# A change to a kernel

A Trainium2 kernel in Tile. Each change is traced through the code before it is run; then its result is given, and at the end why.

## The inputs

From the reference program:

~~~python
D_MODEL = 1024
BATCH = 1
SEQ = 1024
DEPTH = 2
CTX_LEN = 256
GRID_W = 64
Q_BLOCK = 128
ROPE_THETA = 10000.0
NORM_EPS = 1e-6
N_MIXERS = 2
GQA_HEADS = 16
GQA_KV_HEADS = 4
GQA_GROUP = GQA_HEADS // GQA_KV_HEADS
GQA_HEAD_DIM = 64
GQA_WIDTH = GQA_HEADS * GQA_HEAD_DIM
GQA_KV_WIDTH = GQA_KV_HEADS * GQA_HEAD_DIM
GQA_IN_COLS = 2 * GQA_KV_WIDTH + 2 * GQA_WIDTH
GQA_CTX_COLS = 2 * GQA_KV_WIDTH
MLA_HEADS = 16
MLA_NOPE = 64
MLA_ROPE = 32
MLA_V = 64
MLA_Q_LORA = 384
MLA_KV_LORA = 256
MLA_WIDTH = MLA_HEADS * MLA_V
MLA_CTX_COLS = MLA_KV_LORA + MLA_ROPE
MLA_IN_COLS = MLA_CTX_COLS + MLA_Q_LORA + MLA_WIDTH
kernel_name = "hybrid_gqa_mla_diffusion_block"
_drawn_inputs = setup_inputs
def setup_inputs(seed: int = 0) -> dict:
    key = jax.random.key(seed)
    ks = jax.random.split(key, 24)
    D = D_MODEL
    return {
        "x": _normal(ks[0], (BATCH, SEQ, D), 1.0),
        "c": _normal(ks[1], (BATCH, D), 1.0),
        "ctx": _normal(ks[2], (BATCH, CTX_LEN, D), 1.0),
        "c_ctx": _normal(ks[3], (D,), 1.0),
        "l0_w_mod": _normal(ks[4], (D, 3 * D), 0.5 * D ** -0.5),
        "l0_b_mod": _normal(ks[5], (3 * D,), 0.01),
        "l0_norm": _gain(ks[6], D),
        "l0_w_in": _normal(ks[7], (D, GQA_IN_COLS), D ** -0.5),
        "l0_q_norm": _gain(ks[8], GQA_HEAD_DIM),
        "l0_k_norm": _gain(ks[9], GQA_HEAD_DIM),
        "l0_w_out": _normal(ks[10], (GQA_WIDTH, D), GQA_WIDTH ** -0.5),
        "l1_w_mod": _normal(ks[11], (D, 3 * D), 0.5 * D ** -0.5),
        "l1_b_mod": _normal(ks[12], (3 * D,), 0.01),
        "l1_norm": _gain(ks[13], D),
        "l1_w_in": _normal(ks[14], (D, MLA_IN_COLS), D ** -0.5),
        "l1_kv_a_norm": _gain(ks[15], MLA_KV_LORA),
        "l1_w_kv_b": _normal(ks[16], (MLA_KV_LORA, MLA_HEADS * (MLA_NOPE + MLA_V)), MLA_KV_LORA ** -0.5),
        "l1_q_a_norm": _gain(ks[17], MLA_Q_LORA),
        "l1_w_q_b": _normal(ks[18], (MLA_Q_LORA, MLA_HEADS * (MLA_NOPE + MLA_ROPE)), MLA_Q_LORA ** -0.5),
        "l1_q_norm": _gain(ks[19], MLA_NOPE + MLA_ROPE),
        "l1_k_nope_norm": _gain(ks[20], MLA_NOPE),
        "l1_k_rope_norm": _gain(ks[21], MLA_ROPE),
        "l1_w_out": _normal(ks[22], (MLA_WIDTH, D), MLA_WIDTH ** -0.5),
    }
def setup_inputs(seed=0):
    import zlib
    import numpy as np
    out = dict(_drawn_inputs(seed))
    spreads = {}
    factors = {'ctx': 8.0,
     'c_ctx': 3.369,
     'l0_b_mod': 8.0,
     'l0_norm': 8.0,
     'l0_q_norm': 8.0,
     'l0_k_norm': 8.0,
     'l1_b_mod': 8.0,
     'l1_norm': 8.0,
     'l1_kv_a_norm': 8.0,
     'l1_q_a_norm': 8.0,
     'l1_w_q_b': 4.025,
     'l1_q_norm': 8.0,
     'l1_k_nope_norm': 8.0,
     'l1_k_rope_norm': 21.726}
    for name, (base, spread) in spreads.items():
        noise = np.random.default_rng([zlib.crc32(name.encode()), seed]).standard_normal(out[name].shape)
        drawn = base * np.exp(spread * noise) if base else spread * noise
        out[name] = __import__('jax').numpy.asarray(drawn.astype(out[name].dtype))
    for name, factor in factors.items():
        out[name] = (out[name] * factor).astype(out[name].dtype)
    return out
~~~

## The kernel

This version passes the check below. Parts that the changes do not touch are left out, as marked.

~~~python
from contextlib import ExitStack
import numpy as np
import concourse.bass as bass
import concourse.tile as tile
from concourse import mybir
from concourse.masks import make_identity
from concourse._compat import with_exitstack
F32 = mybir.dt.float32
F32R = mybir.dt.float32r
BF16 = mybir.dt.bfloat16
AF = mybir.ActivationFunctionType
ALU = mybir.AluOpType
AX = mybir.AxisListType
PSUM = bass.MemoryType.PSUM
DRAM = bass.MemoryType.DRAM
P = 128
D = 1024
KT = D // P
NL = 1024
NC = 256
NT = NL + NC
TL = NL // P
TT = NT // P
EPS = 1e-6
def raw(ap):
    return ap.bitcast(F32)
@with_exitstack
def hybrid_kernel(ctx: ExitStack, tc: tile.TileContext, ins: dict, out: bass.AP):
    nc = tc.nc
    pe, act, dve, pool, sp = nc.tensor, nc.scalar, nc.vector, nc.gpsimd, nc.sync
# ... lines 31 to 33 left out
    dram = ctx.enter_context(tc.tile_pool(name="dram", bufs=1, space=DRAM))
    ring = ctx.enter_context(tc.tile_pool(name="ring", bufs=2))
    rawp = ctx.enter_context(tc.tile_pool(name="raw", bufs=3))
# ... lines 37 to 45 left out
    q0h = dram.tile([8, P, NT], F32, name="q0h")
    q0l = dram.tile([8, P, NT], F32, name="q0l")
    k0h = dram.tile([2, P, NT], F32, name="k0h")
    k0l = dram.tile([2, P, NT], F32, name="k0l")
# ... lines 50 to 56 left out
    vd = [dram.tile([n, TT, P, 256], F32, name=f"vd{n}") for n in (1, 4)]
# ... lines 58 to 60 left out
        return tc.manual_schedule(engines={engine})
# ... lines 62 to 64 left out
    def mm3(ps, lh, ll, rh, rl, ks, first=True, last=True, between=None):
# ... lines 66 to 72 left out
    def staged(items, *stages):
        items = list(items)
        held = {}
        for t in range(len(items) + len(stages) - 1):
            for j, stage in enumerate(stages):
                i = t - j
                if 0 <= i < len(items):
                    held[i] = stage(items[i], held.get(i))
    def later(item, held):
        return held
    def rstd_of(small, ss, n, tag):
# ... lines 84 to 86 left out
        rs = small.tile([P, w], F32, name=tag + "_rs", tag=tag + "_rs")
# ... lines 88 to 90 left out
        a = ring.tile([P, 4096], dtype, name="wa", tag="wa")
# ... lines 92 to 94 left out
    def sub_any(lo, a, b, share):
        lo_turn[0] += 1
        eng = dve if share and lo_turn[0] % share == 0 else pool
        eng.tensor_sub(lo, a, b)
    def load_weight(w, kt, c0, cols, share=2, slot=None, todo=None):
        a, b = slot or ring_pair()
        wh = a[:, : kt * cols].rearrange("p (k n) -> p k n", n=cols)
        wl = b[:, : kt * cols].rearrange("p (k n) -> p k n", n=cols)
        src = w[:, c0:c0 + cols].rearrange("(k p) n -> p k n", p=P)
        wid = min(cols, 1024)
        step = max(1, 1024 // cols)
        for k in range(0, kt, step):
            for c in range(0, cols, wid):
                n = min(step, kt - k)
                def piece(k=k, n=n, c=c):
                    r = rawp.tile([P, 1024], F32, name="wraw", tag="wraw")
                    rv = r[:, : n * wid].rearrange("p (k n) -> p k n", n=wid)
                    ks, cs = slice(k, k + n), slice(c, c + wid)
                    sp.dma_start(rv, src[:, ks, cs])
                    for j in range(n):
                        act.copy(wh[:, k + j, cs], rv[:, j, :])
                        sub_any(wl[:, k + j, cs], rv[:, j, :], raw(wh[:, k + j, cs]), share)
                if todo is None:
                    piece()
                else:
                    todo.append(piece)
        return wh, wl
# ... lines 122 to 145 left out
    def mod_sections(which, pool_of, bufs, rowp, ps_mod, ps_tp, lag):
        plan = {}
        at_step = 0
        for l, sec, half in which:
            st = {}
            w = ins[f"l{l}_w_mod"]
            cs = slice(half * 512, half * 512 + 512)
            for k in range(KT):
# ... lines 154 to 158 left out
                if k % 4 == 3:
                    def mult(ks=range(k - 3, k + 1), st=st):
# ... lines 161 to 169 left out
            def end(st=st, l=l, sec=sec, half=half, cs=cs):
                if sec == 2:
                    brow = rowp.tile([P, 512], F32, name="modbrow", tag="w512")[:2, :]
                    for r in range(2):
                        sp.dma_start(brow[r:r + 1, :],
                                     ins[f"l{l}_b_mod"][2 * D + cs.start:2 * D + cs.stop].rearrange("(o n) -> o n", o=1))
                    pg = ps_tp.tile([P, 512], F32, name="tp", tag="tp")[:2, :]
                    pe.matmul(pg, lhsT=fold, rhs=st["row"], start=True, stop=True)
                    dve.tensor_add(brow, pg, brow)
                    sp.dma_start(gated[l][:, cs], brow)
                    return
                t = ps_tp.tile([P, 512], F32, name="tp", tag="tp")
                for k in range(KT // 2):
                    pe.matmul(t[:, 2 * k:2 * k + 2], lhsT=st["row"][:, k * P:(k + 1) * P], rhs=fold, start=True, stop=True)
                tv = t[:, :KT].rearrange("p (k j) -> p k j", j=2)
                k0 = 4 * half
                ks = slice(k0, k0 + 4)
                bias = colsT[:, l, 8 * sec + k0:8 * sec + k0 + 4].unsqueeze(2).broadcast_to([P, 4, 2])
                if sec == 0:
                    dve.tensor_tensor(Bv[l][:, ks, :], tv, bias, op=ALU.add)
                else:
                    nw = colsT[:, l, 24 + k0:24 + k0 + 4].unsqueeze(2).broadcast_to([P, 4, 2])
                    s1 = const.tile([P, 4, 2], F32, name="mods1", tag="mods1")
                    dve.tensor_tensor(s1, tv, bias, op=ALU.add)
                    dve.scalar_tensor_tensor(A[l][:, ks, :], s1, 1.0, nw, op0=ALU.add, op1=ALU.mult)
            last = at_step - 1 + lag
            plan.setdefault(last, []).append(rows)
            plan.setdefault(last + min(lag, 2), []).append(end)
        for t in range(max(plan) + 1):
            for fn in plan.get(t, ()):
                fn()
            yield
# ... lines 202 to 214 stand in the diff
        for k2 in k2s:
            t = ps_tp.tile([P, 512], F32, name="tp", tag="tp")
            for kk in range(2):
                for j in range(2):
                    k = 2 * k2 + kk
                    pe.transpose(t[:, kk * 256 + j * P: kk * 256 + (j + 1) * P], xs[j][:, k * P:(k + 1) * P], ident)
            h = tmpp.tile([P, 512], F32, name="hmod", tag="w512")
            for kk in range(2):
                k = 2 * k2 + kk
                dve.tensor_scalar(h[:, kk * 256:(kk + 1) * 256], t[:, kk * 256:(kk + 1) * 256],
                                  A[l][:, k, cond:cond + 1], Bv[l][:, k, cond:cond + 1], op0=ALU.mult, op1=ALU.add)
# ... lines 226 to 232 stand in the diff
        return (lambda k: hh[:, k, cs]), (lambda k: hl[:, k, cs])
    def alloc_hT(st, name, n):
        tiles = st.enter_context(tc.tile_pool(name=name, bufs=1, reuse_waits="tile"))
        return tiles.tile([P, KT, n], F32R, name="hh"), tiles.tile([P, KT, n], F32R, name="hl")
    def gate_slice(l, c, m, s0, n, w, hT, ps_mm, wk):
        hh, hl = hT[0 if s0 < NL else 1]
        hs = slice(s0 % NL, s0 % NL + n)
        ms = slice(m * P, (m + 1) * P)
        ps = ps_mm.tile([P, 512], F32, name="mm", tag="mm")
        mm3(ps[:, :n], lambda k: w[0][:, k, ms], lambda k: w[1][:, k, ms],
            lambda k: hh[:, k, hs], lambda k: hl[:, k, hs], range(KT))
        th = wk.tile([P, 512], F32, name="gth", tag="w512")
        act.activation(th[:, :n], ps[:, :n], AF.Tanh, scale=0.5)
        dve.scalar_tensor_tensor(th[:, :n], th[:, :n], 1.0, ps[:, :n], op0=ALU.add, op1=ALU.mult)
        sp.dma_start(sgd[l][4 * c + m, :, s0:s0 + n], th[:, :n])
    class Attention:
        def __init__(self, l, units, ops):
# ... lines 250 to 254 left out
            self.step = 0
# ... lines 256 to 258 left out
            self.todo = []
            self.spare = None
            self.last_lat = [u for u in units if u["kind"] == "lat"][-1]
        def open_early(self, st):
            l = self.l
            self.kp = st.enter_context(tc.tile_pool(name=f"kp{l}", bufs=self.ops["kbufs"], side="right", reuse_waits="tile"))
            self.qp = st.enter_context(tc.tile_pool(name=f"qp{l}", bufs=self.ops["qbufs"], side="right", reuse_waits="tile"))
            self.ps_m = st.enter_context(tc.tile_pool(name=f"psm{l}", bufs=1, space=PSUM, side="right", reuse_waits="tile"))
# ... lines 267 to 341 left out
            ps = self.ps_s.tile([P, 1024], F32, name="st", tag="st")
# ... lines 343 to 392 left out
        def later(self, *stages):
# ... lines 394 to 400 left out
        def finish(self, u):
# ... lines 402 to 419 left out
            cs = sm.tile([P, 8], F32, name="cs", tag="cs")
# ... lines 421 to 441 left out
            self.later((2, total_up), (4, invert), (6, spread), (8, scale), (10, store))
        def run(self, lead, ahead, extra):
            held = []
            base = self.step
            pairs = [(t, u, u["kts"][i:i + 2]) for t, u in enumerate(self.units) for i in range(0, len(u["kts"]), 2)]
            with in_order(mybir.EngineType.PE):
                for t, u, kts in pairs:
                    if kts[0] == u["kts"][0]:
                        for v in self.units[t:t + 2]:
                            self.load_v(v)
                        while self.started < min(t + 1 + ahead, len(self.units)):
                            self.start_unit()
                    self.maxima(self.step - base + 1 + lead, t + 1 + ahead)
                    self.run_deferred(self.step)
                    if len(held) == 2:
                        self.do_av(*held.pop(0))
                    self.maxima(self.step - base + 2 + lead, t + 1 + ahead)
                    held.append((u, [(kt, self.do_scores(u, kt)) for kt in kts]))
                    if extra and self.step - base >= 5:
                        extra.pop(0)()
                    self.step += 2
                for h in held:
                    self.do_av(*h)
                    self.run_deferred(self.step)
                    self.step += 2
# ... lines 467 to 472 stand in the diff
            oh = op.tile([P, KT, P], F32R, name="oh", tag="oh")
            ol = op.tile([P, KT, P], F32R, name="ol", tag="ol")
            xt = xp.tile([P, D], F32, name="xt", tag="xt")
            ys = [ps_y.tile([P, 512], F32, name="y", tag="mm") for _ in range(2)]
            return oh, ol, xt, ys
        def load_x(tt, t):
            cond = 0 if tt < TL else 1
            if cond not in gb:
                gb[cond] = gp.tile([P, D], F32, name="gb", tag="gb")
                sp.dma_start(gb[cond], gated[l][cond:cond + 1, :].broadcast_to([P, D]))
            sp.dma_start(t[2], resid(tt))
        def load_o(tt, t, ks):
            oh, ol = t[:2]
            cs = slice(tt * P, (tt + 1) * P)
            sp.dma_start(raw(ol[:, ks, :]), od[l][ks, :, cs].rearrange("k p n -> p k n"))
            act.copy(oh[:, ks, :], raw(ol[:, ks, :]))
            dve.tensor_sub(ol[:, ks, :], raw(ol[:, ks, :]), raw(oh[:, ks, :]))
        def mult(t, ks, first, last):
            oh, ol, xt, ys = t
            for n in range(2):
                wh, wl = ws[n]
                mm3(ys[n], lambda k: oh[:, k, :], lambda k: ol[:, k, :],
                    lambda k: wh[:, k, :], lambda k: wl[:, k, :], ks, first, last)
        def add(tt, t):
            oh, ol, xt, ys = t
            cond = 0 if tt < TL else 1
# ... lines 499 to 508 left out
        for tt, t in enumerate(ready):
            load_o(tt, t, slice(0, KT - 1))
        started()
        for tt, t in enumerate(ready):
            load_o(tt, t, slice(KT - 1, KT))
        for tt, t in enumerate(ready):
            load_x(tt, t)
        for t in ready:
            mult(t, range(KT - 1), True, False)
        for tt in range(together):
            mult(ready[tt], range(KT - 1, KT), False, True)
            add(tt, ready[tt])
        for tt in range(together, nt):
            t = load(tt)
            load_o(tt, t, slice(0, KT))
            load_x(tt, t)
            mult(t, range(KT), True, True)
            add(tt, t)
    w_in0 = ins["l0_w_in"]
    st0 = ExitStack()
    stP = ExitStack()
    ps_mm = stP.enter_context(tc.tile_pool(name="psmm0", bufs=3, space=PSUM, reuse_waits="tile"))
    stT = ExitStack()
    ps_tp = stT.enter_context(tc.tile_pool(name="pstp0", bufs=3, space=PSUM, reuse_waits="tile"))
    ps_mod = stT.enter_context(tc.tile_pool(name="psmod0", bufs=2, space=PSUM, reuse_waits="tile"))
    right = dict(side="right", reuse_waits="tile")
    s32 = stT.enter_context(tc.tile_pool(name="conds", bufs=1, **right)).tile([P, KT, 32], F32, name="s32")
    pool.memset(s32, 0.0)
    stR = ExitStack()
    xp = stR.enter_context(tc.tile_pool(name="xp0", bufs=4, **right))
# ... lines 539 to 553 stand in the diff
    lat = st0.enter_context(tc.tile_pool(name="hlat0", bufs=1, reuse_waits="tile"))
    hT = [(lat.tile([P, KT, NL], F32R, name="hh"), lat.tile([P, KT, NL], F32R, name="hl")), None]
    begun = {}
    with tc.tile_pool(name="modw", bufs=1, reuse_waits="tile") as mp:
        gen = mod_sections(((0, 0, 0), (0, 1, 0), (0, 0, 1), (0, 1, 1)), mp, 12, wk, ps_mod, ps_tp, 0)
        with in_order(mybir.EngineType.PE):
            cond_setup(xp, ps_tp)
            for _ in range(KT - 1):
                next(gen)
            cols_setup(xp, ps_tp)
            for _ in range(4):
                next(gen)
            load_pair(0)
            for _ in range(5):
                next(gen)
        wkv = load_weight(w_in0, KT, 0, 512)
        for _ in range(4):
            next(gen)
        modulate(0, 0, xs_all[0], hT, ps_tp, wk, 1, range(2))
        for tt in range(2):
            begun[tt] = ps_mm.tile([P, 512], F32, name="mm", tag="mm")
            proj_part(begun[tt], tt, wkv, 512, range(4), True, False)
        load_pair(1)
        modulate(0, 1, xs_all[1], hT, ps_tp, wk, 1, range(2))
        begun[2] = ps_mm.tile([P, 512], F32, name="mm", tag="mm")
        proj_part(begun[2], 2, wkv, 512, range(4), True, False)
        drain(gen)
    cxt = st0.enter_context(tc.tile_pool(name="hctx0", bufs=1, reuse_waits="tile"))
    hT[1] = (cxt.tile([P, KT, NC], F32R, name="hhc"), cxt.tile([P, KT, NC], F32R, name="hlc"))
    for pair in range(2):
        modulate(0, pair, xs_all[pair], hT, ps_tp, wk, 1, range(2, 4))
    tab = stR.enter_context(tc.tile_pool(name="tab0", bufs=1, **right))
    sg2 = stR.enter_context(tc.tile_pool(name="stg0", bufs=2, **right))
    def rope_gain(nm, tp_):
        cw = tp_.tile([P, TL, 64], F32, name=f"cw_{nm}")
        sw = tp_.tile([P, TL, 64], F32, name=f"sw_{nm}")
        w = tp_.tile([P, 64], F32, name=f"w_{nm}")
        sp.dma_start(cw, ins["rope_cos0"].rearrange("(t p) d -> p t d", p=P))
        sp.dma_start(sw, ins["rope_sin0"].rearrange("(t p) d -> p t d", p=P))
        sp.dma_start(w, ins[f"l0_{nm}_norm"].rearrange("(o d) -> o d", o=1).broadcast_to([P, 64]))
        pool.tensor_mul(cw, cw, w.unsqueeze(1).broadcast_to([P, TL, 64]))
        for h in range(2):
            for s_ in range(2):
                o_ = h * 32 + s_ * 16
                i_ = h * 32 + (1 - s_) * 16
                pool.tensor_mul(sw[:, :, o_:o_ + 16], sw[:, :, o_:o_ + 16],
                                w[:, i_:i_ + 16].unsqueeze(1).broadcast_to([P, TL, 16]))
        return cw, sw, w
    tabs = {"k": rope_gain("k", tab)}
    def head_norm(ps, nh, tt, tabset):
        cw, sw, w = tabset
        n = nh * 64
        sq = wk.tile([P, 512], F32, name="sq", tag="w512")
        act.activation(sq[:, :n], ps, AF.Square)
        ss = small.tile([P, 8], F32, name="hss", tag="hss")
# ... lines 609 to 616 stand in the diff
            p5 = ps.rearrange("p (h a s d) -> p h a s d", a=2, s=2, d=16)
            o5 = t2[:, :n].rearrange("p (h a s d) -> p h a s d", a=2, s=2, d=16)
            sv = sw[:, tt, :].rearrange("p (a s d) -> p a s d", a=2, s=2)
# ... lines 620 to 630 stand in the diff
        for j in range(npair):
            pe.transpose(tp[:, j * P:(j + 1) * P], qn[:, j * P:(j + 1) * P], ident)
        th = sg2.tile([P, 4, P], F32R, name="th", tag="th")
        tl = sg2.tile([P, 4, P], F32R, name="tl", tag="tl")
        split(th[:, :npair, :], tl[:, :npair, :], tp[:, :npair * P].rearrange("p (a n) -> p a n", n=P))
        cs = slice(tt * P, (tt + 1) * P)
        sp.dma_start(dst_h[pair0:pair0 + npair, :, cs].rearrange("a p n -> p a n"), raw(th[:, :npair, :]))
        sp.dma_start(dst_l[pair0:pair0 + npair, :, cs].rearrange("a p n -> p a n"), raw(tl[:, :npair, :]))
    def proj_tile(tt, w, cols, between=None):
        part = begun.pop(tt, None)
# ... lines 641 to 663 stand in the diff
    mods = mod_sections([(l, sec, n) for l, sec in ((0, 2), (1, 0), (1, 1), (1, 2)) for n in range(2)], mp, 8, wk,
                        ps_mod, ps_tp, 2)
# ... lines 666 to 673 stand in the diff
    drain(mods)
    wg0 = load_weight(w_in0, KT, 1536, 512)
    stR.close()
    stT.close()
    wg1 = load_weight(w_in0, KT, 2048, 512)
    def l0_load(u, at):
        kp = at.kp
        g = u["g"]
        r = slice(64 * (g % 2), 64 * (g % 2) + 64)
        lat = u["kind"] == "lat"
        if g not in at.kcache:
            KA = kp.tile([P, NT], F32R, name="KA", tag="KA")
            KB = kp.tile([65, NT], F32R, name="KB", tag="KB")
            sp.dma_start(raw(KA[0:64, :]), k0h[g // 2, r, :])
            sp.dma_start(raw(KA[64:128, :]), k0l[g // 2, r, :])
            sp.dma_start(raw(KB[0:64, :]), k0h[g // 2, r, :])
            pool.memset(raw(KB[64:65, :]), -1.0)
            at.kcache[g] = dict(KA=KA, KB=KB)
        KA, KB = at.kcache[g]["KA"], at.kcache[g]["KB"]
        qp = at.qp if at.started % 4 < 3 else at.qp2
# ... lines 694 to 701 left out
        else:
            for par in range(2):
                r = slice(64 * par, 64 * par + 64)
                cs = slice(512 * par, 512 * par + 512)
# ... lines 706 to 716 left out
    for g in range(4):
        of_g = []
        for j in range(2):
            for par in range(2):
                of_g.append(dict(kind="lat", g=g, h=4 * g + 2 * j + par, pair=2 * g + j, par=par,
                                 vg=(0, 0), vc=64 * g, kts=list(range(TT))))
        units += of_g
    ctxu = [dict(kind="ctx", g=g, vg=(0, 0), vc=64 * g, kts=[8, 9]) for g in range(4)]
    for g, pos in ((0, 4), (1, 9), (3, 18), (2, 19)):
        units.insert(pos, ctxu[g])
    def gate_path(l, c, w, hT, nt, ps_mm, wk):
        for m in range(4):
            for s0 in range(0, nt, 512):
                gate_slice(l, c, m, s0, min(512, nt - s0), w, hT, ps_mm, wk)
    at = Attention(0, units, dict(scale=0.125, load=l0_load, scores=l0_scores, kbufs=2, qbufs=3, vw=256))
    stE = ExitStack()
    with tc.tile_pool(name="wkg0a", bufs=4, **right) as wkg:
        gate_path(0, 0, wg0, hT, NT, ps_mm, wkg)
    at.open_early(stE)
    at.start_unit()
    with tc.tile_pool(name="wkg0b", bufs=2, **right) as wkg:
# ... lines 738 to 744 stand in the diff
    stP.close()
    st0.close()
    pieces = []
    wo = [load_weight(ins["l0_w_out"], KT, 512 * n, 512, 0, todo=pieces) for n in range(2)]
    stL, stLP = ExitStack(), ExitStack()
    at.open_late(stL, stLP)
    at.run(14, 3, pieces)
    stLP.close()
    stE.close()
    w_in1 = ins["l1_w_in"]
    stl, stc, stP = ExitStack(), ExitStack(), ExitStack()
    stT = ExitStack()
# ... lines 757 to 764 stand in the diff
        stO = ExitStack()
        op = stO.enter_context(tc.tile_pool(name="opp0", bufs=3, **right))
        hold = []
        hT1 = []
        def flush(upto):
            while len(hold) >= upto and hold:
                pair, xs = hold.pop(0)
                modulate(1, pair, xs, hT1, ps_tp, wk)
        xs_of = {}
        def sink0(tt, xt):
            if tt < TL:
                sp.dma_start(x1d[tt * P:(tt + 1) * P, :], xt)
            norm_rows(xt, small)
            xs_of.setdefault(tt // 2, []).append(xt)
            if tt % 2 == 0:
                flush(1)
            else:
                hold.append((tt // 2, xs_of[tt // 2]))
        def started0():
            at.flush()
            stL.close()
            hT1.append(alloc_hT(stl, "hlat1", NL))
        def resid0(tt):
            return x_in[tt * P:(tt + 1) * P, :] if tt < TL else ctx_in[(tt - TL) * P:(tt - TL + 1) * P, :]
# ... lines 789 to 831 stand in the diff
            act.activation(sq[:, :256], ps[:, :256], AF.Square, accum_out=ss[:, 0:1])
            act.activation(sq[:, 256:288], ps[:, 256:288], AF.Square, accum_out=ss[:, 1:2])
            ms = small.tile([P, 2], F32, name="kvms", tag="kvms")
            dve.tensor_scalar(ms[:, 0:1], ss[:, 0:1], 1.0 / 256, EPS, op0=ALU.mult, op1=ALU.add)
            dve.tensor_scalar(ms[:, 1:2], ss[:, 1:2], 1.0 / 32, EPS, op0=ALU.mult, op1=ALU.add)
            rs = small.tile([P, 2], F32, name="kvrs", tag="kvrs")
            pool.tensor_tensor(rs, ms, mhalf[:, :2], op=ALU.pow)
            kn = wk.tile([P, 512], F32, name="kvn", tag="w512")
            dve.scalar_tensor_tensor(kn[:, :256], ps[:, :256], rs[:, 0:1], w_kva, op0=ALU.mult, op1=ALU.mult)
            dve.scalar_tensor_tensor(kn[:, 256:288], ps[:, 256:288], rs[:, 1:2], w_kr, op0=ALU.mult, op1=ALU.mult)
            if tt < TL:
                r_ = kn[:, 256:288]
                t2 = small.tile([P, 2, 2, 8], F32, name="krt2", tag="krt2")
                rv = r_.rearrange("p (a s d) -> p a s d", a=2, s=2)
                sv = sinB[:, tt, :].rearrange("p (a s d) -> p a s d", a=2, s=2)
                for s_ in range(2):
                    pool.tensor_mul(t2[:, :, s_, :], rv[:, :, 1 - s_, :], sv[:, :, s_, :])
                t3 = small.tile([P, 32], F32, name="krt3", tag="krt3")
                pool.tensor_mul(t3, r_, cosB[:, tt, :])
                pool.tensor_add(r_, t3, t2.rearrange("p a s d -> p (a s d)"))
            return kn
        def kv_latent(tt, kn):
            cs = slice(tt * P, (tt + 1) * P)
            tp = ps_tp.tile([P, 512], F32, name="tp", tag="tp")
            for j in range(2):
                pe.transpose(tp[:, j * P:(j + 1) * P], kn[:, j * P:(j + 1) * P], ident)
# ... lines 858 to 870 left out
        def kv_expand(tt, kv):
            kvh, kvl = kv
            held, todo = [], []
            for g2 in range(2):
# ... lines 875 to 883 left out
                ss = small.tile([P, 8], F32, name="kss", tag="kss")
                dve.reduce_sum(ss, sq.rearrange("p (h d) -> p h d", d=64), axis=AX.X)
                rs = rstd_of(small, ss, 64, "kn")
                if g2:
                    scale_k(*todo[0])
                v = sg2.tile([P, 512], F32, name="v1", tag="v1")
                act.copy(v, psv)
                sp.dma_start(vd[1][2 * g2:2 * g2 + 2, tt].rearrange("g p n -> p g n"), v.rearrange("p (g n) -> p g n", g=2))
                kn = wk.tile([P, 512], F32, name="kn", tag="w512")
                held.append(kn)
                todo.append((kn, psk, rs))
            scale_k(*todo[1])
            return held
        def kv_store(tt, held):
            cs = slice(tt * P, (tt + 1) * P)
            for g2 in range(2):
                kn = held[g2]
                tp = ps_tp.tile([P, 512], F32, name="tp", tag="tp")
                for j in range(4):
                    pe.transpose(tp[:, j * P:(j + 1) * P], kn[:, j * P:(j + 1) * P], ident)
                th = sg2.tile([P, 4, P], F32R, name="th", tag="th")
                tl = sg2.tile([P, 4, P], F32R, name="tl", tag="tl")
                tv = tp.rearrange("p (a n) -> p a n", n=P)
                act.activation(th, tv, AF.Copy, scale=w_kn)
                dve.scalar_tensor_tensor(tl, tv, w_kn, raw(th), op0=ALU.mult, op1=ALU.subtract)
                sp.dma_start(k1h[4 * g2:4 * g2 + 4, :, cs].rearrange("a p n -> p a n"), raw(th))
# ... lines 910 to 915 stand in the diff
        h = u["h"]
        r = slice(64 * (h % 2), 64 * (h % 2) + 64)
        KH = kp.tile([97, NT], F32R, name="KH", tag="KH")
        KL = kp.tile([96, NT], F32R, name="KL", tag="KL")
        QH = qp.tile([97, NL], F32R, name="QH", tag="QH")
        QL = qp.tile([96, NL], F32R, name="QL", tag="QL")
        sp.dma_start(raw(KH[0:64, :]), k1h[h // 2, r, :])
        sp.dma_start(raw(KH[64:96, :]), kr1h)
        pool.memset(raw(KH[96:97, :]), -1.0)
        sp.dma_start(raw(QH[0:96, :]), q1h[h])
        sp.dma_start(raw(KL[0:64, :]), k1l[h // 2, r, :])
        sp.dma_start(raw(KL[64:96, :]), kr1l)
        sp.dma_start(raw(QL), q1l[h])
# ... lines 929 to 935 left out
    for p_ in range(8):
        for par in range(2):
            h = 2 * p_ + par
            units.append(dict(kind="lat", h=h, pair=p_, par=par, vg=(h // 4, 128 * (h // 2 % 2)), vc=64 * par,
                              kts=list(range(TT))))
    at = Attention(1, units, dict(scale=float(96 ** -0.5), load=l1_load, scores=l1_scores,
                                  kbufs=3, qbufs=3, vw=128))
    stE = ExitStack()
    with ExitStack() as st:
        wk = st.enter_context(tc.tile_pool(name="wk1c", bufs=8, **right))
        sg2 = st.enter_context(tc.tile_pool(name="stg1b", bufs=2, **right))
        latp = st.enter_context(tc.tile_pool(name="latp1b", bufs=3, **right))
        wqp = st.enter_context(tc.tile_pool(name="wqp", bufs=1, **right))
        small = st.enter_context(tc.tile_pool(name="sml1c", bufs=3, **right))
        tab = st.enter_context(tc.tile_pool(name="tab1c", bufs=1, **right))
# ... lines 951 to 961 left out
        def q_compress(tt, _):
# ... lines 963 to 966 left out
            rs = rstd_of(small, ss, 384, "qa")
            qn = wk.tile([P, 512], F32, name="qan", tag="w512")
            dve.scalar_tensor_tensor(qn[:, :384], ps[:, :384], rs, w_qa, op0=ALU.mult, op1=ALU.mult)
            return qn
        def q_latent(tt, qn):
            cs = slice(tt * P, (tt + 1) * P)
# ... lines 973 to 981 left out
        def q_fetch(tt, _):
            cs = slice(tt * P, (tt + 1) * P)
# ... lines 984 to 988 left out
        def q_expand(tt, c, w, lat):
            qah, qal = lat
            held = []
            for q4 in range(2):
                ns = slice(384 * q4, 384 * q4 + 384)
                ps = ps_mm.tile([P, 512], F32, name="mm", tag="mm")
# ... lines 995 to 1000 left out
                rs = rstd_of(small, ss, 96, "q")
                pv = ps[:, :384].rearrange("p (h d) -> p h d", d=96)
                t1 = wk.tile([P, 512], F32, name="t1", tag="w512")
                t1v = t1[:, :384].rearrange("p (h d) -> p h d", d=96)
                dve.tensor_tensor(t1v, pv, cwq[:, tt, :].unsqueeze(1).broadcast_to([P, 4, 96]), op=ALU.mult)
                t2 = small.tile([P, 4, 2, 2, 8], F32, name="qt2", tag="qt2")
# ... lines 1007 to 1015 left out
        def q_store(tt, c, held):
            cs = slice(tt * P, (tt + 1) * P)
            for q4 in range(2):
# ... lines 1019 to 1025 left out
                sp.dma_start(q1h[h0:h0 + 4, :, cs].rearrange("a p n -> p a n"), raw(th[:96]))
                sp.dma_start(q1l[h0:h0 + 4, :, cs].rearrange("a p n -> p a n"), raw(tl[:96]))
        wqb = [load_weight(ins["l1_w_q_b"], 3, 0, 768,
                           slot=[wqp.tile([P, 2304], F32R, name=n) for n in ("wqa1", "wqb1")])]
        wg = load_weight(w_in1, KT, 672, 512)
        slices = [(m, s0) for m in range(4) for s0 in (0, 512)]
# ... lines 1032 to 1035 left out
        def gate(plan):
            def fn(tt, held):
                for _ in range(plan[tt]):
                    gate_slice(1, 0, *todo_g.pop(0), 512, wg, hT, ps_mm, wk)
                return held
            return fn
        todo_g = list(slices)
        staged(range(TL), q_compress, q_latent, later, expand(0), gate((0, 0, 0, 0, 0, 1, 1, 1)), later, store(0))
        wqb.append(load_weight(ins["l1_w_q_b"], 3, 768, 768))
        wg1 = load_weight(w_in1, KT, 1184, 512)
        staged(range(TL), q_fetch, expand(1), gate((0, 1, 0, 1, 0, 1, 1, 1)), store(1))
    stQ.close()
    stT.close()
    at.open_early(stE)
    with tc.tile_pool(name="wkg1", bufs=4, **right) as wkg:
# ... lines 1051 to 1057 stand in the diff
    stP.close()
    stl.close()
    pieces = []
    wo = [load_weight(ins["l1_w_out"], KT, 512 * n, 512, 0, todo=pieces) for n in range(2)]
    stL, stLP = ExitStack(), ExitStack()
    at.open_late(stL, stLP)
    at.run(14, 2, pieces)
    stLP.close()
    stE.close()
    with ExitStack() as st:
        op = st.enter_context(tc.tile_pool(name="opp1", bufs=4, **right))
        xp = st.enter_context(tc.tile_pool(name="xpp1", bufs=3, **right))
        gp = st.enter_context(tc.tile_pool(name="gp1", bufs=1, **right))
        ps_y = st.enter_context(tc.tile_pool(name="psy1", bufs=6, **rpsum))
        def sink1(tt, xt, ns=slice(0, D)):
            sp.dma_start(out[0, tt * P:(tt + 1) * P, ns], xt[:, ns])
        def started1():
            at.flush()
            stL.close()
        out_proj(1, wo, lambda tt: x1d[tt * P:(tt + 1) * P, :], sink1, TL, op, xp, gp, ps_y, 3, started1, True)
_INS = ["x", "c", "ctx", "c_ctx", "l0_w_mod", "l0_b_mod", "l0_norm", "l0_w_in", "l0_q_norm", "l0_k_norm", "l0_w_out",
        "l1_w_mod", "l1_b_mod", "l1_norm", "l1_w_in", "l1_kv_a_norm", "l1_w_kv_b", "l1_q_a_norm", "l1_w_q_b",
        "l1_q_norm", "l1_k_nope_norm", "l1_k_rope_norm", "l1_w_out"]
# ... lines 1081 to 1106 left out
~~~

## The check

Each version is built for the chip and then run in the instruction-level simulator with its race detector on. The run must end, and the outputs must be finite and agree with the reference within bounds. A version can fail by a data race, a semaphore race, a deadlock, NaN or inf, wrong values, a read of memory that it has not written, or a refusal by the build. The simulator fills memory that was never written with NaN and refuses most reads of bytes that still belong to an earlier tile. Tile gives a tile its slot at its first write; tiles of one tag take their slots in the order in which the code first writes them, while other ready work may be reordered; a deadlock over slots is found when the kernel is built.

## Change 1, to the kernel above

~~~diff
--- before.py
+++ after.py
@@ -202,13 +202,17 @@
     def drain(gen):
         for _ in gen:
             pass
-    def norm_rows(xt, small):
+    def norm_rows(xt, small, split_end=False):
         junk = small.tile([P, D], BF16, name="junk", tag="junk", bufs=1)
         ss = small.tile([P, 1], F32, name="xss", tag="xss")
         act.activation(junk, xt, AF.Square, accum_out=ss)
         rs = rstd_of(small, ss, D, "x")
-        dve.tensor_scalar(xt, xt, rs, None, op0=ALU.mult)
-    def modulate(l, pair, xs, hT, ps_tp, tmpp, share=2, k2s=range(KT // 2)):
+        def end():
+            dve.tensor_scalar(xt, xt, rs, None, op0=ALU.mult)
+        if not split_end:
+            end()
+        return end
+    def modulate(l, pair, xs, hT, ps_tp, tmpp, share=2, k2s=range(KT // 2), rest=None):
         cond = 1 if pair == 4 else 0
         hh, hl = hT[cond]
         cs = slice(0, 256) if cond else slice(pair * 256, pair * 256 + 256)
@@ -226,7 +230,12 @@
             hv = h.rearrange("p (k n) -> p k n", k=2)
             hi = hh[:, 2 * k2:2 * k2 + 2, cs]
             act.copy(hi, hv)
-            sub_any(hl[:, 2 * k2:2 * k2 + 2, cs], hv, raw(hi), share)
+            def low(k2=k2, hv=hv, hi=hi):
+                sub_any(hl[:, 2 * k2:2 * k2 + 2, cs], hv, raw(hi), share)
+            if rest is None:
+                low()
+            else:
+                rest.append(low)
     def h_cols(hT, tt):
         hh, hl = hT[0 if tt < TL else 1]
         cs = slice((tt % TL) * P, (tt % TL + 1) * P)
@@ -467,6 +476,16 @@
             self.run_deferred(self.step)
         def flush(self):
             self.run_deferred(1 << 30)
+    def bcast(tab, name, n):
+        t = tab.tile([P, n], F32, name="bc_" + name)
+        sp.dma_start(t, ins[name].rearrange("(o d) -> o d", o=1).broadcast_to([P, n]))
+        return t
+    def rope_tables(tab):
+        cosB = tab.tile([P, TL, 32], F32, name="cosB")
+        sinB = tab.tile([P, TL, 32], F32, name="sinB")
+        sp.dma_start(cosB, ins["rope_cos1"].rearrange("(t p) d -> p t d", p=P))
+        sp.dma_start(sinB, ins["rope_sin1"].rearrange("(t p) d -> p t d", p=P))
+        return cosB, sinB
     def out_proj(l, ws, resid, sink, nt, op, xp, gp, ps_y, together, started, by_half):
         gb = {}
         def load(tt):
@@ -539,15 +558,18 @@
     wk = stR.enter_context(tc.tile_pool(name="wk0", bufs=5, **right))
     small = stR.enter_context(tc.tile_pool(name="sml0", bufs=3, **right))
     xs_all = {}
-    def load_pair(pair):
+    def load_xs(pair):
         xs_all[pair] = []
         for j in range(2):
             tt = 2 * pair + j
             xt = xp.tile([P, D], F32, name="xt", tag="xt")
             src = x_in[tt * P:(tt + 1) * P, :] if tt < TL else ctx_in[(tt - TL) * P:(tt - TL + 1) * P, :]
             sp.dma_start(xt, src)
+            xs_all[pair].append(xt)
+    def load_pair(pair):
+        load_xs(pair)
+        for xt in xs_all[pair]:
             norm_rows(xt, small)
-            xs_all[pair].append(xt)
     def proj_part(ps, tt, w, cols, ks, first, last, between=None):
         lh, ll = h_cols(hT, tt)
         mm3(ps[:, :cols], lh, ll, lambda k: w[0][:, k, :], lambda k: w[1][:, k, :], ks, first, last, between)
@@ -609,8 +631,8 @@
         dve.reduce_sum(ss[:, :nh], sq[:, :n].rearrange("p (h d) -> p h d", d=64), axis=AX.X)
         rs = rstd_of(small, ss[:, :nh], 64, f"h{nh}")
         pv = ps.rearrange("p (h d) -> p h d", d=64)
-        t1 = wk.tile([P, 512], F32, name="t1", tag="w512")
-        t1v = t1[:, :n].rearrange("p (h d) -> p h d", d=64)
+        t1 = wk.tile([P, n], F32, name="t1", tag="t1", bufs=3)
+        t1v = t1.rearrange("p (h d) -> p h d", d=64)
         if tt < TL:
             dve.tensor_tensor(t1v, pv, cw[:, tt, :].unsqueeze(1).broadcast_to([P, nh, 64]), op=ALU.mult)
             t2 = wk.tile([P, 512], F32, name="t2", tag="w512")
@@ -620,11 +642,13 @@
             for s_ in range(2):
                 dve.tensor_tensor(o5[:, :, :, s_, :], p5[:, :, :, 1 - s_, :],
                                   sv[:, :, s_, :].unsqueeze(1).broadcast_to([P, nh, 2, 16]), op=ALU.mult)
-            pool.tensor_add(t1[:, :n], t1[:, :n], t2[:, :n])
+            pool.tensor_add(t1, t1, t2[:, :n])
         else:
             dve.tensor_tensor(t1v, pv, w.unsqueeze(1).broadcast_to([P, nh, 64]), op=ALU.mult)
-        dve.tensor_tensor(t1v, t1v, rs.unsqueeze(2).broadcast_to([P, nh, 64]), op=ALU.mult)
-        return t1
+        def end():
+            dve.tensor_tensor(t1v, t1v, rs.unsqueeze(2).broadcast_to([P, nh, 64]), op=ALU.mult)
+            return t1
+        return end
     def head_store(qn, nh, tt, dst_h, dst_l, pair0):
         tp = ps_tp.tile([P, 512], F32, name="tp", tag="tp")
         npair = nh // 2
@@ -641,23 +665,51 @@
         ps = ps_mm.tile([P, 512], F32, name="mm", tag="mm") if part is None else part
         proj_part(ps, tt, w, cols, range(KT) if part is None else range(4, KT), part is None, True, between)
         return ps
-    def kv_stage(tt, _):
-        if tt % 2 == 0 and 2 <= tt and tt + 2 < TT:
-            load_pair(tt // 2 + 1)
-        ps = proj_tile(tt, wkv, 512)
-        kn = head_norm(ps[:, :256], 4, tt, tabs["k"])
-        v = wk.tile([P, 512], F32, name="v0", tag="w512")
-        act.copy(v[:, :256], ps[:, 256:512])
-        sp.dma_start(vd[0][0, tt], v[:, :256])
-        if tt % 2 == 0 and 2 <= tt and tt + 2 < TT:
-            modulate(0, tt // 2 + 1, xs_all[tt // 2 + 1], hT, ps_tp, wk)
-        return kn
-    staged(range(TT), kv_stage, lambda tt, kn: head_store(kn, 4, tt, k0h, k0l, 0))
-    wq0 = load_weight(w_in0, KT, 512, 512)
+    pieces = []
+    wq0 = load_weight(w_in0, KT, 512, 512, todo=pieces)
+    load_xs(2)
+    ended, halves, low = {}, [], []
+    def mod_half(pair, k2s):
+        for k2 in k2s:
+            modulate(0, pair, xs_all[pair], hT, ps_tp, wk, 2, (k2,), low)
+    with tc.manual_schedule(engines={mybir.EngineType.PE, mybir.EngineType.DVE}):
+        for tt in range(TT + 2):
+            if tt >= 2:
+                head_store(ended[tt - 2], 4, tt - 2, k0h, k0l, 0)
+            if 1 <= tt <= TT:
+                ended[tt - 1] = ended[tt - 1]()
+            if tt in (1, 3):
+                load_xs(tt // 2 + 3)
+            if tt == TT or tt > TT:
+                continue
+            norms = []
+            if tt in (1, 3, 5):
+                norms = [norm_rows(xt, small, True) for xt in xs_all[tt // 2 + 2]]
+            if tt in (2, 4, 6):
+                halves = [(tt // 2 + 1, (0, 1)), (tt // 2 + 1, (2, 3))]
+            n = 4 if tt in begun else KT
+            def between(i):
+                if halves and i in (n // 3, 2 * n // 3):
+                    mod_half(*halves.pop(0))
+                elif low and i > n // 3:
+                    low.pop(0)()
+            ps = proj_tile(tt, wkv, 512, between)
+            while low:
+                low.pop(0)()
+            v = wk.tile([P, 512], F32, name="v0", tag="w512")
+            ended[tt] = head_norm(ps[:, :256], 4, tt, tabs["k"])
+            act.copy(v[:, :256], ps[:, 256:512])
+            sp.dma_start(vd[0][0, tt], v[:, :256])
+            for end in norms:
+                end()
+            if tt % 2 and pieces:
+                pieces.pop(0)()
+    while pieces:
+        pieces.pop(0)()
     stR.close()
     stR = ExitStack()
     tabs["q"] = rope_gain("q", stR.enter_context(tc.tile_pool(name="tabq0", bufs=1, **right)))
-    wk = stR.enter_context(tc.tile_pool(name="wk0q", bufs=6, **right))
+    wk = stR.enter_context(tc.tile_pool(name="wk0q", bufs=5, **right))
     sg2 = stR.enter_context(tc.tile_pool(name="stg0q", bufs=2, **right))
     small = stR.enter_context(tc.tile_pool(name="sml0q", bufs=3, **right))
     mp = stR.enter_context(tc.tile_pool(name="modw2", bufs=1, **right))
@@ -666,8 +718,8 @@
     def q_chunk(c, w):
         def first(tt, _):
             ps = proj_tile(tt, w, 512, lambda k: k % 2 and (c or tt >= 3) and next(mods, None))
-            return head_norm(ps, 8, tt, tabs["q"])
-        staged(range(TT), first, lambda tt, qn: head_store(qn, 8, tt, q0h, q0l, 4 * c))
+            return head_norm(ps, 8, tt, tabs["q"])()
+        staged(range(TT), first, later, lambda tt, qn: head_store(qn, 8, tt, q0h, q0l, 4 * c))
     wq1 = load_weight(w_in0, KT, 1024, 512)
     q_chunk(0, wq0)
     q_chunk(1, wq1)
@@ -738,7 +790,7 @@
         for m in range(4):
             for s0 in range(0, NT, 512):
                 gate_slice(0, 1, m, s0, min(512, NT - s0), wg1, hT, ps_mm, wkg)
-                if m or s0 == 1024:
+                if m:
                     at.maxima(at.done + 2, 2)
                 at.step += 1
                 at.run_deferred(at.step)
@@ -757,8 +809,19 @@
     rpsum = dict(space=PSUM, reuse_waits="tile")
     ps_mm = stP.enter_context(tc.tile_pool(name="psmm1", bufs=4, **rpsum))
     ps_tp = stT.enter_context(tc.tile_pool(name="pstp1", bufs=4, **rpsum))
+    stQ = ExitStack()
+    qtab = stQ.enter_context(tc.tile_pool(name="tab1b", bufs=1, **right))
+    w_kva = bcast(qtab, "l1_kv_a_norm", 256)
+    w_kr = bcast(qtab, "l1_k_rope_norm", 32)
+    w_kn = qtab.tile([P, 1], F32, name="w_kn")
+    for j in range(2):
+        sp.dma_start(w_kn[64 * j:64 * j + 64, :], ins["l1_k_nope_norm"].rearrange("(d o) -> d o", o=1))
+    cosB, sinB = rope_tables(qtab)
+    w_qa = bcast(qtab, "l1_q_a_norm", 384)
+    w_q = bcast(qtab, "l1_q_norm", 96)
+    stX = ExitStack()
+    xp = stX.enter_context(tc.tile_pool(name="xpp0", bufs=3, **right))
     with ExitStack() as st:
-        xp = st.enter_context(tc.tile_pool(name="xpp0", bufs=4, **right))
         gp = st.enter_context(tc.tile_pool(name="gp0", bufs=1, **right))
         wk = st.enter_context(tc.tile_pool(name="wk1a", bufs=3, **right))
         small = st.enter_context(tc.tile_pool(name="sml1a", bufs=3, **right))
@@ -789,43 +852,27 @@
         out_proj(0, wo, resid0, sink0, TT, op, xp, gp, ps_mm, 2, started0, False)
         stO.close()
         hT1.append(alloc_hT(stc, "hctx1", NC))
-        flush(1)
     hT = hT1
     def proj1(tt, w, cols):
         ps = ps_mm.tile([P, 512], F32, name="mm", tag="mm")
         lh, ll = h_cols(hT, tt)
         mm3(ps[:, :cols], lh, ll, lambda k: w[0][:, k, :], lambda k: w[1][:, k, :], range(KT))
         return ps
-    def bcast(tab, name, n):
-        t = tab.tile([P, n], F32, name="bc_" + name)
-        sp.dma_start(t, ins[name].rearrange("(o d) -> o d", o=1).broadcast_to([P, n]))
-        return t
-    def rope_tables(tab):
-        cosB = tab.tile([P, TL, 32], F32, name="cosB")
-        sinB = tab.tile([P, TL, 32], F32, name="sinB")
-        sp.dma_start(cosB, ins["rope_cos1"].rearrange("(t p) d -> p t d", p=P))
-        sp.dma_start(sinB, ins["rope_sin1"].rearrange("(t p) d -> p t d", p=P))
-        return cosB, sinB
-    stQ = ExitStack()
-    qtab = stQ.enter_context(tc.tile_pool(name="tab1b", bufs=1, **right))
-    w_qa = bcast(qtab, "l1_q_a_norm", 384)
-    w_q = bcast(qtab, "l1_q_norm", 96)
-    cosB, sinB = rope_tables(qtab)
     with ExitStack() as st:
-        tab = st.enter_context(tc.tile_pool(name="tab1a", bufs=1, **right))
-        wk = st.enter_context(tc.tile_pool(name="wk1b", bufs=6, **right))
+        wk = st.enter_context(tc.tile_pool(name="wk1b", bufs=5, **right))
         sg2 = st.enter_context(tc.tile_pool(name="stg1a", bufs=2, **right))
-        latp = st.enter_context(tc.tile_pool(name="latp1a", bufs=4, **right))
+        latp = st.enter_context(tc.tile_pool(name="latp1a", bufs=3, **right))
         small = st.enter_context(tc.tile_pool(name="sml1b", bufs=3, **right))
-        w_kva = bcast(tab, "l1_kv_a_norm", 256)
-        w_kr = bcast(tab, "l1_k_rope_norm", 32)
-        w_kn = tab.tile([P, 1], F32, name="w_kn")
-        for j in range(2):
-            sp.dma_start(w_kn[64 * j:64 * j + 64, :], ins["l1_k_nope_norm"].rearrange("(d o) -> d o", o=1))
         wkvr = load_weight(w_in1, KT, 0, 288)
-        wkvb = load_weight(ins["l1_w_kv_b"], 2, 0, 2048, 1)
+        pieces = []
+        wkvb = load_weight(ins["l1_w_kv_b"], 2, 0, 2048, 1, todo=pieces)
         wkv_v = [w.rearrange("p k (h c d) -> p k h c d", c=2, d=64) for w in wkvb]
         def kv_compress(tt, _):
+            if pieces:
+                pieces.pop(0)()
+            if tt == 2:
+                pair, xs = hold.pop(0)
+                modulate(1, pair, xs, hT, ps_tp, wk)
             ps = proj1(tt, wkvr, 288)
             ss = small.tile([P, 2], F32, name="kvss", tag="kvss")
             sq = wk.tile([P, 512], F32, name="sq", tag="w512")
@@ -910,6 +957,7 @@
                 sp.dma_start(k1l[4 * g2:4 * g2 + 4, :, cs].rearrange("a p n -> p a n"), raw(tl))
         with in_order(mybir.EngineType.DVE):
             staged(range(TT), kv_compress, kv_latent, later, later, kv_expand, kv_store)
+    stX.close()
     stc.close()
     def l1_load(u, at):
         qp, kp = at.qp, at.kp
@@ -1051,7 +1099,7 @@
         at.start_unit()
         for c, m, s0 in [(0, *v) for v in todo_g] + [(1, *v) for v in slices]:
             gate_slice(1, c, m, s0, 512, (wg, wg1)[c], hT, ps_mm, wkg)
-            if at.step > 1:
+            if at.step > 2:
                 at.maxima(at.done + 3, 2)
             at.step += 1
             at.run_deferred(at.step)
~~~

### Trace

1. Hunks in order.
- `norm_rows` can return its final DVE multiply as `end`. `modulate` can queue its low-part subtraction in `rest`.
- `bcast` and `rope_tables` move earlier.
- `load_pair` splits into `load_xs` plus norms.
- `head_norm`: `t1` gets its own tag, bufs=3, and the `rs` multiply becomes `end`.
- Layer 0 kv: `staged` becomes a loop with PE and DVE in code order. `wq0` arrives in pieces; `xt`, `w512`, `tp` and `mm` are touched.
- Layer 0 q: `wk0q` goes 6 to 5 and one `later` stage is added.
- Gate hunks: fewer early `maxima` calls.
- Layer 1: `qtab` opens before `out_proj`, `xpp0` goes 4 to 3 and outlives it in `stX`, and the last flush moves to `kv_compress` at tt == 2. `wk1b` goes 6 to 5, `latp1a` 4 to 3, and `wkvb` comes in pieces.

2. Pair schedule. `load_xs(2)` precedes the loop; tt=1 loads pair 3 and tt=3 loads pair 4. Norms: tt=1 pair 2, tt=3 pair 3, tt=5 pair 4. Modulation: tt=2 pair 2, tt=4 pair 3, tt=6 pair 4. Projections need pair 2 at tt=4, pair 3 at tt=6, pair 4 at tt=8. Each producer comes first. The four `xt` slots: pair 2 replaces pair 0, whose last read is `modulate(..., range(2, 4))`; pair 3 replaces pair 1 likewise; pair 4 at tt=3 replaces pair 2, modulated at tt=2.

3. Does `between` always fire? At tt=2 `begun` holds the tile, so n=4 and i must be 1 and 2. The body of `mm3` is left out. With a running index, both halves pop at tt=2. If it passed k (4 to 7), the halves would stay until tt=3, where n=8 pops them at 2 and 5. Pair 4's loads would then wait for those reads, and nothing before those reads needs pair 4; pair 2 would still be ready for tt=4. Either reading is sound.

4. Deferred closures. `low(k2=k2, hv=hv, hi=hi)` binds its values, and `cs`, `hl` belong to its own call. At tt=2: i=1 makes two `h`, i=2 two more, i=3 pops one low, and `while low` drains three. Four `h` are live in five `w512` slots. The preceding `sq`, `t2`, `v0` are freed by ACT, `pool.tensor_add` and a DMA, none of which needs a later DVE or PE instruction. At tt=4 (n=8) the pops at 3, 4, 6, 7 keep it lower.

5. Ordered PE and DVE together. At tt=4 PE has `head_store(2)`, whose `t1` was finished by DVE at tt=3. Then come matmuls, two `tp`, matmuls, two `tp`. The third modulation `tp` wants the slot of `head_store`, read by an earlier split; the fourth wants the first modulation `tp`, read by an earlier DVE `h`. `mm` has three slots: tt=3 needs tile 0 free, and `end` reads only `t1` and `rs`, so PSUM is not held by the deferral. No cycle appears.

6. `ended` indices. At iteration tt, `head_store` takes `ended[tt-2]`, already replaced by `t1` at tt-1. The last trips, tt=10 and 11, store 8 and 9, and `end(9)` runs at tt=10. At most two `t1` are live. In the q phase, `first(tt)` precedes `store(tt-2)`: three live in three slots, and the next one needs a tile already stored in code.

7. Weight pieces. `wq0`: wid 512, step 2, four pieces, popped at tt=1,3,5,7. `wkvb`: wid 1024, step 1, 2 × 2 = four pieces, popped at tt=0..3; `kv_expand(0)` runs at t=4. All bytes are written before the first read, under the same views.

8. `xpp0` with three slots. Tiles 0 and 1 load, 2 takes the third, and `sink0(2)` flushes pair 0 before tile 3 loads. Tile 4 takes the other freed slot while 2 and 3 are held. After tt=9, `hold` keeps pair 4; `hold.pop(0)` at tt=2 modulates it into `hT[1]`, allocated by `hctx1`, long before `proj1(8)`. Norms were completed there because `split_end` is false. Right-side nesting is `stQ`, `stX`, `st`, closed in reverse.

9. `latp1a` with three slots. Latent is stage 1 and expand stage 4. At t=4 the code writes `latent(3)` before `expand(0)`, so latents 0, 1, 2, 3 are wanted in three slots. Is that a deadlock? Only DVE is ordered here. Latent 3's first write waits for the expand(0) matmuls on PE, which may move ahead. They need `wkvb` (pieces done at t≤3), latent 0, and PSUM. The allocations inside `kv_expand` are left out, but it uses `psk` and `psv` for two `g2`: four tiles at one bank each. `psmm1` has four; tile 4 of `kv_compress` is freed by `kn` writes that precede latent 3 on DVE. So those matmuls wait on no DVE instruction behind the blocked subtraction. At t=5 the `psk` tiles of expand(0) are likewise freed by earlier `scale_k`. This costs freedom but forms no cycle.

10. `wk1b` with five. At t≥5 the peak while writing the second `kn` is `kvn(t)`, two old `kn`, two new `kn`: five. The square was already reduced on DVE. At t+1, `kvn(t)`, two `kn`, then `sq` or, once its activations have finished, the new `kvn`: four; the two old ones were stored. It fits exactly.

11. Space in layer 1 kv, bytes per partition: ring 65536, raw 12288, hlat1 65536, hctx1 16384, qtab 5152, xp 12288, wk 10240, sg2 12288, latp about 6144, small about 3392, giving about 209248 against the about 208 KiB usable that the Trainium skill's SBUF page leaves after the descriptor scratch. Constants and some tiles are left out, so the total cannot be closed. Layer 0 kv: 159744 + 1024 + 16384 + 13312 + 4352 + 8192 and about 2900 of small, near 205900. The q phase grows by 4096; its modulation tiles are left out.

12. Gate hunks. Skipping one `maxima` call delays work; `run` calls it again with an absolute target. Its body is left out, and nothing printed depends on the dropped call.

13. Weighing. No data or value fault was found: every moved read has its writer earlier, and Tile orders the accesses. The riskiest change is the fourth latent in three slots, closed by `in_order(mybir.EngineType.DVE)` leaving PE free and by four PSUM banks. What remains is a build-time slot cycle or a space overflow in unseen lines. The forecast is a pass.

Verdict before the run: it passes the check (chance of passing: 80 in 100).

### Result

The version passed the check.

## Why change 1 passed

A near version deadlocked:

~~~text
DeadlockException: Deadlock detected!
Tile wa_9058 (needed by I-9062, InstTensorCopy from kernel.py::115) is waiting for a slot of tag 'wa' (without tag= or offset=, a tile's tag is its name) of pool 'ring' (bufs=2); all of that tag's slots are held by wa_7623, wa_7647.
Tile wraw_9072 (needed by I-9073, InstDMACopy from kernel.py::113) is waiting for a slot of tag 'wraw' (without tag= or offset=, a tile's tag is its name) of pool 'raw' (bufs=3); all of that tag's slots are held by wraw_7860, wraw_9060, wraw_9066.
Tile kvh_7850 (needed by I-7852, InstTensorCopy from kernel.py::63) is waiting for a slot of tag 'lat_h' of pool 'latp1a' (bufs=1); all of that tag's slots are held by kvh_7749.
[cut]
~~~

From that version to this one:

~~~diff
--- before.py
+++ after.py
@@ -821,5 +821,5 @@
     w_q = bcast(qtab, "l1_q_norm", 96)
     stX = ExitStack()
-    xp = stX.enter_context(tc.tile_pool(name="xpp0", bufs=4, **right))
+    xp = stX.enter_context(tc.tile_pool(name="xpp0", bufs=3, **right))
     with ExitStack() as st:
         gp = st.enter_context(tc.tile_pool(name="gp0", bufs=1, **right))
@@ -862,6 +862,6 @@
         wk = st.enter_context(tc.tile_pool(name="wk1b", bufs=5, **right))
         sg2 = st.enter_context(tc.tile_pool(name="stg1a", bufs=2, **right))
-        latp = st.enter_context(tc.tile_pool(name="latp1a", bufs=1, **right))
-        small = st.enter_context(tc.tile_pool(name="sml1b", bufs=2, **right))
+        latp = st.enter_context(tc.tile_pool(name="latp1a", bufs=3, **right))
+        small = st.enter_context(tc.tile_pool(name="sml1b", bufs=3, **right))
         wkvr = load_weight(w_in1, KT, 0, 288)
         pieces = []
~~~

The tightest place is the layer 1 k/v pipeline, `staged(range(TT), kv_compress, kv_latent, later, later, kv_expand, kv_store)`, with DVE in code order. A latent is written at stage 1 and read at stage 4, so the near version's `bufs=1` makes latent 1 wait at t=2 for `kv_expand(0)`, written at t=4.

That expansion needs all four `wkvb` pieces. The fourth is issued inside `kv_compress(3)`, and `load_weight(..., 2, 0, 2048, 1, todo=pieces)` passes share 1, so `sub_any` always picks DVE. Its subtraction therefore stands behind latent 1's blocked DVE subtraction: a cycle.

The message fits. kvh_7850 waits on kvh_7749, likely latents 1 and 0, and the held wraw_7860 is likely the fourth piece. The `wa` wait is likely a later weight load queued behind it.

`latp = st.enter_context(tc.tile_pool(name="latp1a", bufs=3, **right))` removes the cycle. Latents 0, 1 and 2 get slots at once. The first to wait is latent 3 at t=4, after every piece and after compress 4 in DVE order. The weights are then whole, and all four `mm` banks can become free for `kv_expand(0)`. The rule comes from the code plus the message: an in-order engine must not wait for a slot whose release needs its own later instruction. `sml1b` (2 to 3) and `xpp0` (4 to 3) also changed; their separate effects were not run.

On a chip. No chip run of this version is shown, and a pass in the simulator leaves that open.

The trace in hindsight. The forecast was right. Step 9 decided it: it found the fourth latent wanting one of three slots and closed it with "pieces done at t≤3", DVE order and four banks. Recounted, that holds. It did not say that share 1 puts every `wkvb` subtraction on DVE, which is what makes piece timing decisive.

One detail of step 4 is false: `sq` is written by ACT but last read by `dve.reduce_sum`, so a DVE instruction frees it, not ACT. That reduction stands earlier in DVE order, so the step's conclusion holds. Steps 3, 4, 9, 11 and 12 rested partly on left-out lines: the `mm3` callback, allocations in `kv_expand`, constants, and the `maxima` body. The pass settles the step 13 doubts about a build-time slot cycle and space. Which argument `mm3` passes stays unsettled, since either reading works.

To carry over. When a pool feeding a delayed stage is resized under an in-order engine, find the first write that must wait for a slot and check that everything its release needs, deferred weight pieces on that same engine included, stands earlier in that engine's order.
